# A change to a kernel

A Trainium2 kernel in Tile. Each change is traced through the code before it is run; then its result is given, and at the end why.

## The reference

~~~python
import jax, jax.numpy as jnp
from jax import lax
import numpy as np
D_MODEL = 2048
BATCH = 1
SEQ = 512
DEPTH = 1
D_MIX = D_MODEL
GM_WIDTH = D_MIX // 2
LRU_WIDTH = D_MIX - GM_WIDTH
CHUNK = 128
GM_HEADS = 8
GM_HEAD_DIM = GM_WIDTH // GM_HEADS
LRU_HEADS = 8
LRU_BLOCK = LRU_WIDTH // LRU_HEADS
LRU_CONV = 4
LRU_C = 8.0
FFN_MULT = 3
D_FF = FFN_MULT * D_MODEL
FFN_CONV = 3
IN_COLS = 2 * GM_WIDTH + 2 * LRU_WIDTH
RMS_EPS = 1e-6
LN_EPS = 1e-5
kernel_name = "hymba_style_gmlp_rglru_convffn"
def _rmsnorm(x, g):
    xf = x.astype(jnp.float32)
    y = xf * lax.rsqrt(jnp.mean(xf * xf, axis=-1, keepdims=True) + RMS_EPS)
    return (y * g.astype(jnp.float32)).astype(x.dtype)
def _layernorm(x, g, b):
    xf = x.astype(jnp.float32)
    mu = jnp.mean(xf, axis=-1, keepdims=True)
    xc = xf - mu
    y = xc * lax.rsqrt(jnp.mean(xc * xc, axis=-1, keepdims=True) + LN_EPS)
    return (y * g.astype(jnp.float32) + b.astype(jnp.float32)).astype(x.dtype)
def _causal_dwconv(x, w, b):
    k_width = w.shape[0]
    s = x.shape[1]
    xp = jnp.pad(x, ((0, 0), (k_width - 1, 0), (0, 0)))
    y = b
    for k in range(k_width):
        y = y + xp[:, k:k + s] * w[k]
    return y
def _spatial_gating(z, v_g, v_b, ws, bs):
    u, v = jnp.split(z, 2, axis=-1)
    v = _layernorm(v, v_g, v_b)
    bsz, s, _ = v.shape
    vc = v.reshape(bsz, s // CHUNK, CHUNK, GM_HEADS, GM_HEAD_DIM)
    mask = jnp.tril(jnp.ones((CHUNK, CHUNK), dtype=bool))
    w = jnp.where(mask[None], ws, jnp.zeros((), ws.dtype))
    mixed = jnp.einsum('hts,bcshd->bcthd', w, vc) + bs.T[None, None, :, :, None]
    return u * mixed.reshape(bsz, s, GM_WIDTH)
def _lru_combine(left, right):
    a1, b1 = left
    a2, b2 = right
    return a1 * a2, a2 * b1 + b2
def _rg_lru(x, wa, ba, wx, bx, lam):
    bsz, s, w = x.shape
    xh = x.reshape(bsz, s, LRU_HEADS, LRU_BLOCK)
    r = jax.nn.sigmoid(jnp.einsum('bshi,hij->bshj', xh, wa) + ba).reshape(bsz, s, w)
    i = jax.nn.sigmoid(jnp.einsum('bshi,hij->bshj', xh, wx) + bx).reshape(bsz, s, w)
    log_a = -LRU_C * r.astype(jnp.float32) * jax.nn.softplus(-lam.astype(jnp.float32))
    a = jnp.exp(log_a)
    mult = jnp.sqrt(-jnp.expm1(2.0 * log_a))
    b = mult * (i * x).astype(jnp.float32)
    _, h = lax.associative_scan(_lru_combine, (a, b), axis=1)
    return h.astype(x.dtype)
def setup_inputs(seed: int = 0) -> dict:
    key = jax.random.key(seed)
    ks = jax.random.split(key, 24)
    f32 = jnp.float32
    L = DEPTH
    def nrm(k, shape, scale):
        return jax.random.normal(k, shape, f32) * scale
    x = jax.random.normal(ks[0], (BATCH, SEQ, D_MODEL), f32)
    norm1_g = 1.0 + nrm(ks[1], (L, D_MODEL), 0.05)
    w_in = nrm(ks[2], (L, D_MODEL, IN_COLS), D_MODEL ** -0.5)
    gm_v_g = 1.0 + nrm(ks[3], (L, GM_WIDTH), 0.05)
    gm_v_b = nrm(ks[4], (L, GM_WIDTH), 0.02)
    gm_ws = nrm(ks[5], (L, GM_HEADS, CHUNK, CHUNK), CHUNK ** -0.5)
    gm_bs = 1.0 + nrm(ks[6], (L, GM_HEADS, CHUNK), 0.1)
    lru_conv_w = nrm(ks[7], (L, LRU_CONV, LRU_WIDTH), LRU_CONV ** -0.5)
    lru_conv_b = nrm(ks[8], (L, LRU_WIDTH), 0.02)
    lru_wa = nrm(ks[9], (L, LRU_HEADS, LRU_BLOCK, LRU_BLOCK), LRU_BLOCK ** -0.5)
    lru_ba = nrm(ks[10], (L, LRU_HEADS, LRU_BLOCK), 0.02)
    lru_wx = nrm(ks[11], (L, LRU_HEADS, LRU_BLOCK, LRU_BLOCK), LRU_BLOCK ** -0.5)
    lru_bx = nrm(ks[12], (L, LRU_HEADS, LRU_BLOCK), 0.02)
    a_c = jax.random.uniform(ks[13], (L, LRU_WIDTH), f32, 0.9, 0.999)
    a_base = a_c ** (1.0 / LRU_C)
    lru_lambda = jnp.log(a_base) - jnp.log1p(-a_base)
    gm_out_g = 1.0 + nrm(ks[14], (L, GM_WIDTH), 0.05)
    lru_out_g = 1.0 + nrm(ks[15], (L, LRU_WIDTH), 0.05)
    w_out = nrm(ks[16], (L, D_MIX, D_MODEL), D_MIX ** -0.5)
    norm2_g = 1.0 + nrm(ks[17], (L, D_MODEL), 0.05)
    ffn_w_up = nrm(ks[18], (L, D_MODEL, 2 * D_FF), D_MODEL ** -0.5)
    ffn_conv_w = nrm(ks[19], (L, FFN_CONV, 2 * D_FF), FFN_CONV ** -0.5)
    ffn_conv_b = nrm(ks[20], (L, 2 * D_FF), 0.02)
    ffn_w_down = nrm(ks[21], (L, D_FF, D_MODEL), D_FF ** -0.5)
    final_g = 1.0 + nrm(ks[22], (D_MODEL,), 0.05)
    return {
        "x": x, "norm1_g": norm1_g, "w_in": w_in,
        "gm_v_g": gm_v_g, "gm_v_b": gm_v_b, "gm_ws": gm_ws, "gm_bs": gm_bs,
        "lru_conv_w": lru_conv_w, "lru_conv_b": lru_conv_b,
        "lru_wa": lru_wa, "lru_ba": lru_ba, "lru_wx": lru_wx, "lru_bx": lru_bx,
        "lru_lambda": lru_lambda, "gm_out_g": gm_out_g, "lru_out_g": lru_out_g,
        "w_out": w_out, "norm2_g": norm2_g, "ffn_w_up": ffn_w_up,
        "ffn_conv_w": ffn_conv_w, "ffn_conv_b": ffn_conv_b, "ffn_w_down": ffn_w_down,
        "final_g": final_g,
    }
def reference(x, norm1_g, w_in, gm_v_g, gm_v_b, gm_ws, gm_bs, lru_conv_w, lru_conv_b,
              lru_wa, lru_ba, lru_wx, lru_bx, lru_lambda, gm_out_g, lru_out_g, w_out,
              norm2_g, ffn_w_up, ffn_conv_w, ffn_conv_b, ffn_w_down, final_g):
    for l in range(DEPTH):
        h = _rmsnorm(x, norm1_g[l])
        p = jnp.einsum('bsd,de->bse', h, w_in[l])
        z_gm = p[..., :2 * GM_WIDTH]
        g_lru = p[..., 2 * GM_WIDTH:2 * GM_WIDTH + LRU_WIDTH]
        x_lru = p[..., 2 * GM_WIDTH + LRU_WIDTH:]
        y_gm = _spatial_gating(jax.nn.gelu(z_gm), gm_v_g[l], gm_v_b[l], gm_ws[l], gm_bs[l])
        xr = _causal_dwconv(x_lru, lru_conv_w[l], lru_conv_b[l])
        y_lru = _rg_lru(xr, lru_wa[l], lru_ba[l], lru_wx[l], lru_bx[l], lru_lambda[l])
        y_lru = y_lru * jax.nn.gelu(g_lru)
        y = jnp.concatenate([_rmsnorm(y_gm, gm_out_g[l]), _rmsnorm(y_lru, lru_out_g[l])], axis=-1)
        x = x + jnp.einsum('bse,ed->bsd', y, w_out[l])
        h = _rmsnorm(x, norm2_g[l])
        up = jnp.einsum('bsd,df->bsf', h, ffn_w_up[l])
        up = _causal_dwconv(up, ffn_conv_w[l], ffn_conv_b[l])
        gate, val = jnp.split(up, 2, axis=-1)
        x = x + jnp.einsum('bsf,fd->bsd', jax.nn.gelu(gate) * val, ffn_w_down[l])
    return _rmsnorm(x, final_g)
_drawn_inputs = setup_inputs
def setup_inputs(seed=0):
    import zlib
    import numpy as np
    out = dict(_drawn_inputs(seed))
    spreads = {}
    factors = {'gm_v_g': 3.986, 'gm_v_b': 23.824, 'lru_ba': 24.114, 'lru_bx': 8.0, 'ffn_conv_b': 4.751}
    for name, (base, spread) in spreads.items():
        noise = np.random.default_rng([zlib.crc32(name.encode()), seed]).standard_normal(out[name].shape)
        drawn = base * np.exp(spread * noise) if base else spread * noise
        out[name] = __import__('jax').numpy.asarray(drawn.astype(out[name].dtype))
    for name, factor in factors.items():
        out[name] = (out[name] * factor).astype(out[name].dtype)
    return out
~~~

## The kernel

This version passes the check below.

~~~python
from contextlib import ExitStack
import concourse.bass as bass
import concourse.tile as tile
from concourse import mybir
from concourse._compat import with_exitstack
from concourse.masks import make_identity
F32 = mybir.dt.float32
F32R = mybir.dt.float32r
I32 = mybir.dt.int32
AF = mybir.ActivationFunctionType
ALU = mybir.AluOpType
P = 128
S = 512
D = 2048
KT = D // P
NS = S // P
NH = 8
RMS_EPS = 1e-6
LN_EPS = 1e-5
LOG2E = 1.4426950408889634
LN2_HI = 0.693359375
LN2_LO = -2.12194440e-4
V_N1 = 0
V_CW = V_N1 + 16
V_CB = V_CW + 32
V_BA = V_CB + 8
V_BX = V_BA + 8
V_LAM = V_BX + 8
V_GG = V_LAM + 8
V_LG = V_GG + 8
V_N2 = V_LG + 8
V_FW = V_N2 + 16
V_FB = V_FW + 288
V_END = V_FB + 96
B_U, B_V, B_G, B_X = 0, 2, 4, 6
NG = 12
NP = 24
CHUNKS = [range(0, 8), range(8, 16), range(16, 22)]
TAIL = 22
SLOTS = {1: (6, 5), 2: (4, 4), 3: (0, 6), 4: (5, 0), 5: (2, 2), 6: (1, 1), 7: (3, 3)}
ORDER = (1, 2, 6, 5, 3, 7, 4)
AHEAD = 600
EVAC = 150
def made_units():
    n_up = 24 * 8
    starts = [n_up + 4 * (c[0] - CHUNKS[0][0]) for c in CHUNKS]
    whole = list(range(8))
    for c, s in zip(CHUNKS, starts):
        whole += range(s - 8, s + len(c))
    end = starts[-1] + 4 * len(CHUNKS[-1])
    return whole, [u for u in range(n_up, end) if u not in whole]
@with_exitstack
def hybrid_block(ctx: ExitStack, tc: tile.TileContext, x, xT, w_in, w_out, w_up, w_dn, w_m4, w_m2, w_dl, wab, wsT, vec, bs, vgb, fg, out):
    nc = tc.nc
    const = ctx.enter_context(tc.tile_pool(name="const", bufs=1))
    def pool(name, side, bufs=1):
        return tc.alloc_tile_pool(name=name, bufs=bufs, side=side, reuse_waits="tile")
    def psum(name, bufs):
        return tc.alloc_tile_pool(name=name, bufs=bufs, space=bass.MemoryType.PSUM, reuse_waits="tile")
    rp = pool("rp", "right", 4)
    mx = pool("mx", "right")
    wp = pool("wp", "right")
    tp = pool("tp", "left")
    pp = psum("pp", 8)
    def bank():
        return pp.tile([P, S], F32, name="ps", tag="ps")
    def tmp(name, n=S):
        return tp.tile([P, S + 4], F32, name=name, tag="t", bufs=15)[:, 0:n]
    vc = const.tile([P, V_END], F32, name="vc")
    with tc.high_priority(offset=2000):
        nc.scalar.dma_start(vc[:, 0:V_CW], vec[:, 0:V_CW])
    zeros = tmp("zeros", P)
    nc.vector.memset(zeros, 0.0)
    warm = bank()
    for _ in range(8):
        nc.tensor.matmul(warm[:, 0:P], lhsT=zeros, rhs=zeros, start=True, stop=True)
    table = const.tile([P, 1], F32, name="table")
    nc.scalar.activation(table, zeros[:, 0:1], AF.Gelu_apprx_tanh)
    ident = const.tile([P, P], F32, name="ident")
    make_identity(nc, ident)
    tiny = const.tile([P, 1], F32, name="tiny")
    nc.gpsimd.memset(tiny, 1e-36)
    ones = const.tile([P, 1], F32, name="ones")
    nc.gpsimd.memset(ones, 1.0)
    def col(at):
        return vc[:, at:at + 1]
    def split(h, l, src):
        nc.scalar.copy(h, src)
        nc.vector.tensor_tensor(l, src, h.bitcast(F32), ALU.subtract)
    def split_scaled(h, l, src, g):
        nc.scalar.activation(h, src, AF.Identity, scale=g)
        nc.vector.scalar_tensor_tensor(l, src, g, h.bitcast(F32), ALU.mult, ALU.subtract)
    def wchunk(src, with_row=None):
        parts = []
        with tc.high_priority(offset=AHEAD):
            raw = wp.tile([P, 4, 512], F32, name="wraw", tag="wraw", bufs=2)
            srcv = src.rearrange("p (a b) -> p a b", a=4)
            if with_row is None:
                nc.sync.dma_start(raw, srcv)
            for i in range(2):
                h = wp.tile([P, 2, 512], F32R, name="wh", tag="wh", bufs=3)
                l = wp.tile([P, 2, 512], F32R, name="wl", tag="wl", bufs=3)
                if with_row is None:
                    split(h, l, raw[:, 2 * i:2 * i + 2])
                else:
                    for kk in range(2):
                        split_rows, squares, width = with_row(2 * i + kk)
                        cuts = range(0, 512, width)
                        for c in cuts:
                            nc.sync.dma_start(raw[:, 2 * i + kk, c:c + width], srcv[:, 2 * i + kk, c:c + width])
                        split_rows()
                        for c in cuts:
                            split(h[:, kk, c:c + width], l[:, kk, c:c + width], raw[:, 2 * i + kk, c:c + width])
                        squares()
                parts.append((h, l))
        return parts
    def mm3(ps, a, b, start, stop):
        ah, al = a
        bh, bl = b
        nc.tensor.matmul(ps, lhsT=ah, rhs=bh, start=start, stop=False)
        nc.tensor.matmul(ps, lhsT=ah, rhs=bl, start=False, stop=False)
        nc.tensor.matmul(ps, lhsT=al, rhs=bh, start=False, stop=stop)
    def sl(pair, *idx):
        return tuple(t[idx] for t in pair)
    def cols(pair, i):
        return tuple(t[:, i * P:(i + 1) * P] for t in pair)
    def project(w, block, act, channel_major, between=None, with_row=None):
        ps = [bank() for _ in range(4)]
        def load(kc):
            return wchunk(w[block, kc], with_row and (lambda kk: with_row(kc * 4 + kk)))
        ahead = load(0)
        for kc in range(4):
            parts = ahead
            for i, wt in enumerate(parts):
                for kk in range(2):
                    k = kc * 4 + i * 2 + kk
                    for j in range(4):
                        if channel_major:
                            a, b = sl(wt, slice(None), kk, slice(j * P, (j + 1) * P)), act[k]
                        else:
                            a, b = cols(act[k], j), sl(wt, slice(None), kk, slice(None))
                        mm3(ps[j], a, b, k == 0, k == KT - 1)
            if kc < 3:
                ahead = load(kc + 1)
            if between is not None:
                between(kc)
        return ps
    def add_square(acc, y, first):
        if first:
            nc.scalar.activation(acc, y, AF.Square)
        else:
            sq = tmp("sq")
            nc.scalar.activation(sq, y, AF.Square)
            nc.vector.tensor_tensor(acc, acc, sq, ALU.add)
    def rsqrt(dst, v):
        n = v.shape[-1]
        y = mx.tile([P, n], F32, name="rs_y", tag="rs_y", bufs=2)
        t = mx.tile([P, n], F32, name="rs_t", tag="rs_t", bufs=2)
        p = mx.tile([P, n], F32, name="rs_p", tag="rs_p", bufs=2)
        nc.vector.tensor_scalar(t.bitcast(I32), v.bitcast(I32), 1, None, ALU.logical_shift_right)
        nc.vector.tensor_scalar(y.bitcast(I32), t.bitcast(I32), -1.0, float(0x5F3759DF), ALU.mult, ALU.add)
        nc.vector.scalar_tensor_tensor(t, y, -0.5, y, ALU.mult, ALU.mult)
        nc.vector.tensor_tensor(t, t, v, ALU.mult)
        nc.vector.scalar_tensor_tensor(y, t, 1.5, y, ALU.add, ALU.mult)
        nc.vector.tensor_tensor(t, y, y, ALU.mult)
        nc.vector.tensor_tensor(t, t, v, ALU.mult)
        nc.vector.tensor_scalar(p, t, 0.375, -1.25, ALU.mult, ALU.add)
        nc.vector.tensor_tensor(t, t, p, ALU.mult)
        nc.vector.scalar_tensor_tensor(dst, t, 1.875, y, ALU.add, ALU.mult)
    def rms_rstd(dst, sums, width, n):
        m = sums.shape[-1]
        v = mx.tile([P, n], F32, name="rms_v", tag="rms_v", bufs=2)
        if m > 1:
            nc.vector.tensor_reduce(v, sums, mybir.AxisListType.X, ALU.add)
            sums = v
        else:
            sums = sums[:, :, 0]
        nc.vector.tensor_scalar(v, sums, 1.0 / width, RMS_EPS, ALU.mult, ALU.add)
        rsqrt(dst, v)
    def channel_rstd(dst, sq, width):
        ps = bank()
        for st in range(NS):
            nc.tensor.matmul(ps[:, st:st + 1], lhsT=sq[:, st * P:(st + 1) * P], rhs=ones, start=True, stop=True)
        rms_rstd(dst, ps[:, 0:NS].rearrange("p (a b) -> p a b", b=1), width, NS)
    def along_free(dst, r):
        ps = bank()
        for st in range(NS):
            b = mx.tile([P, P], F32, name="rb", tag="rb", bufs=2)
            nc.vector.tensor_copy(b, r[:, st:st + 1].to_broadcast([P, P]))
            nc.tensor.transpose(ps[:, st * P:(st + 1) * P], b, ident)
        nc.vector.tensor_copy(dst, ps)
    yl = pool("yl", "left")
    yraw = yl.tile([P, NH, S], F32, name="yraw")
    xp = pool("xp", "left")
    xg = []
    sqx = mx.tile([P, S], F32, name="sqs")
    rstd1 = const.tile([P, NS], F32, name="rstd1")
    rstd1b = mx.tile([P, S], F32, name="rstdb")
    def norm1(kc):
        if kc == 1:
            nc.sync.dma_start(vc[:, V_CW:V_END], vec[:, V_CW:V_END])
        elif kc == 2:
            channel_rstd(rstd1, sqx, D)
        elif kc == 3:
            along_free(rstd1b, rstd1)
    def load_rows(k):
        upto = k + 1 if k < 4 else min(KT, 4 + (k - 3) * 3 // 2)
        first = len(xg)
        rows = [tmp("xt") for _ in range(first, upto)]
        for n, xt in enumerate(rows):
            nc.sync.dma_start(xt, xT[:, first + n])
            xg.append(tuple(xp.tile([P, S], F32R, name=f"xg{c}", tag=f"xg{c}", bufs=KT) for c in "hl"))
        def split_rows():
            for n, xt in enumerate(rows):
                split_scaled(*xg[first + n], xt, col(V_N1 + first + n))
        def squares():
            for n, xt in enumerate(rows):
                add_square(sqx, xt, first + n == 0)
        return split_rows, squares, 512 if k else 256
    E = mybir.EngineType
    with tc.manual_schedule(engines={E.SP, E.Activation, E.DVE}):
        px0 = project(w_in, B_X, xg, True, norm1, load_rows)
    def small(name):
        return const.tile([P, NH], F32, name=name)
    lam = vc[:, V_LAM:V_LAM + 8]
    nl, nx, nr, ne, c2 = small("nl"), small("nx"), small("nr"), small("ne"), small("c2")
    nc.vector.tensor_scalar(nl, lam, -1.0, 0.0, ALU.mult, ALU.max)
    nc.vector.tensor_scalar(nx, lam, -1.0, None, ALU.mult)
    nc.vector.tensor_tensor(nx, nx, lam, ALU.min)
    nc.vector.tensor_scalar(nx, nx, -87.0, None, ALU.max)
    nc.vector.tensor_scalar(ne, nx, LOG2E, 12582912.0, ALU.mult, ALU.add)
    nc.vector.tensor_scalar(ne, ne, 12582912.0, None, ALU.subtract)
    nc.vector.scalar_tensor_tensor(nr, ne, -LN2_HI, nx, ALU.mult, ALU.add)
    nc.vector.scalar_tensor_tensor(nr, ne, -LN2_LO, nr, ALU.mult, ALU.add)
    nc.vector.tensor_scalar(c2, nr, 1.0 / 5040, None, ALU.mult)
    for f in (720, 120, 24, 6, 2, 1):
        nc.vector.scalar_tensor_tensor(c2, c2, 1.0 / f, nr, ALU.add, ALU.mult)
    nc.vector.tensor_scalar(nx.bitcast(I32), ne, 127.0, 8388608.0, ALU.add, ALU.mult)
    nc.vector.scalar_tensor_tensor(ne, c2, 1.0, nx, ALU.add, ALU.mult)
    nc.vector.tensor_scalar(nr, ne, 2.0, None, ALU.add)
    nc.vector.reciprocal(nr, nr)
    nc.vector.tensor_tensor(nr, ne, nr, ALU.mult)
    nc.vector.tensor_tensor(nx, nr, nr, ALU.mult)
    nc.vector.tensor_scalar(c2, nx, 1.0 / 15, None, ALU.mult)
    for f in (13, 11, 9, 7, 5, 3):
        nc.vector.scalar_tensor_tensor(c2, c2, 1.0 / f, nx, ALU.add, ALU.mult)
    nc.vector.scalar_tensor_tensor(c2, c2, 1.0, nr, ALU.add, ALU.mult)
    nc.vector.scalar_tensor_tensor(c2, c2, 2.0, nl, ALU.mult, ALU.add)
    nc.vector.tensor_scalar(c2, c2, 4.0, None, ALU.mult)
    def padded(ps, scale, pad):
        t = tmp("pad", S + 4)
        nc.gpsimd.memset(t[:, 0:pad], 0.0)
        with tc.high_priority(offset=EVAC):
            nc.vector.tensor_tensor(t[:, pad:pad + S], ps, scale, ALU.mult)
        return t
    def taps(dst, t, width, at, step, bias):
        nc.scalar.activation(dst, t[:, width - 1:width - 1 + S], AF.Identity, bias=bias, scale=col(at + (width - 1) * step))
        for i in range(width - 2, -1, -1):
            nc.vector.scalar_tensor_tensor(dst, t[:, i:i + S], col(at + i * step), dst, ALU.mult, ALU.add)
    def lru_in(ps, half):
        xr4 = rp.tile([P, 4, S], F32, name="xr4", tag="r")
        rows = [padded(ps[j], rstd1b, 3) for j in range(4)]
        for j in range(4):
            e = half * 4 + j
            taps(xr4[:, j], rows[j], 4, V_CW + e, 8, col(V_CB + e))
        return xr4
    ga = {}
    def load_gate(e):
        raw = tmp("graw", 2 * P).rearrange("p (a b) -> p a b", a=2)
        nc.gpsimd.dma_start(raw, wab[e])
        ga[e] = tuple(xp.tile([P, 2, P], F32R, name=f"ga{n}", tag=f"ga{n}", bufs=4) for n in "hl")
        split(*ga[e], raw)
    def gate_rows(xr4, j):
        pair = tuple(yl.tile([P, S], F32R, name=f"xr{n}", tag=f"xr{n}", bufs=2) for n in "hl")
        split(*pair, xr4[:, j])
        return pair
    def lru_gate(pair, xr4, t4, half, j):
        e = half * 4 + j
        gates = []
        for n in range(2):
            ps = bank()
            mm3(ps, sl(ga[e], slice(None), n, slice(None)), pair, True, True)
            t = tmp("gate")
            nc.scalar.activation(t, ps, AF.Sigmoid, bias=col((V_BA, V_BX)[n] + e))
            gates.append(t)
        nc.scalar.activation(t4[:, j], gates[0], AF.Tanh, scale=c2[:, e:e + 1])
        nc.vector.tensor_tensor(xr4[:, j], gates[1], xr4[:, j], ALU.mult)
    sqs = sqx
    def lru_roots(t4):
        roots = [tmp("root") for _ in range(4)]
        for j in range(4):
            nc.scalar.activation(roots[j], t4[:, j], AF.Sqrt, bias=tiny)
        return roots
    def lru_scan(ix4, t4, roots, half, j):
        t, s, b = t4[:, j], roots[j], ix4[:, j]
        p = tmp("p")
        nc.scalar.activation(p, t, AF.Identity, bias=1.0)
        q = tmp("q")
        nc.vector.reciprocal(q, s)
        nc.vector.tensor_tensor(q, q, t, ALU.mult)
        nc.vector.tensor_tensor(q, q, s, ALU.add)
        nc.vector.tensor_tensor(b, b, q, ALU.mult)
        nc.vector.reciprocal(s, p)
        nc.vector.tensor_tensor(b, b, s, ALU.mult)
        nc.vector.scalar_tensor_tensor(t, t, 1.0, s, ALU.subtract, ALU.mult, reverse0=True)
        nc.vector.tensor_tensor_scan(yraw[:, half * 4 + j], t, b, 0.0, ALU.mult, ALU.add)
    def lru_out(gl, half, j):
        y = yraw[:, half * 4 + j]
        nc.vector.tensor_tensor(y, y, gl[j], ALU.mult)
        add_square(sqs, y, half + j == 0)
    def gelu_gate(ps):
        gl = []
        for j in range(4):
            g = tmp("g")
            with tc.high_priority(offset=EVAC):
                nc.vector.tensor_tensor(g, ps[j], rstd1b, ALU.mult)
            nc.scalar.activation(g, g, AF.Gelu_apprx_tanh)
            gl.append(g)
        return gl
    def gates_of(xr4, half):
        t4 = rp.tile([P, 4, S], F32, name="t4", tag="r")
        pairs = [gate_rows(xr4, 0)]
        def step(kc):
            if kc < 3:
                pairs.append(gate_rows(xr4, kc + 1))
            lru_gate(pairs[kc], xr4, t4, half, kc)
        return t4, step
    load_gate(0)
    xr0 = lru_in(px0, 0)
    t0, step0 = gates_of(xr0, 0)
    def in_x1(kc):
        load_gate(1 + kc)
        step0(kc)
    px1 = project(w_in, B_X + 1, xg, True, in_x1)
    xr1 = lru_in(px1, 1)
    roots0 = lru_roots(t0)
    def in_g0(kc):
        if kc < 3:
            load_gate(5 + kc)
        if kc % 2 == 0:
            lru_scan(xr0, t0, roots0, 0, kc // 2)
    gl0 = gelu_gate(project(w_in, B_G, xg, True, in_g0))
    t1, step1 = gates_of(xr1, 1)
    def in_g1(kc):
        step1(kc)
        if kc < 2:
            lru_scan(xr0, t0, roots0, 0, 2 + kc)
        else:
            for j in (2 * kc - 4, 2 * kc - 3):
                lru_out(gl0, 0, j)
    gl1 = gelu_gate(project(w_in, B_G + 1, xg, True, in_g1))
    roots1 = lru_roots(t1)
    def in_v(i, kc):
        if kc % 2 == 0:
            lru_scan(xr1, t1, roots1, 1, 2 * i + kc // 2)
        else:
            lru_out(gl1, 1, 2 * i + kc // 2)
    def gelu_rows(b, between):
        ps = project(w_in, b, xg, False, between)
        t = rp.tile([P, NS, S], F32, name="uv", tag="r")
        for st in range(NS):
            nc.scalar.activation(t[:, st], ps[st], AF.Gelu_apprx_tanh, scale=rstd1[:, st:st + 1])
        return t
    vv = [gelu_rows(B_V + i, lambda kc: in_v(i, kc)) for i in range(2)]
    bn = const.tile([P, NS, 2, 6], F32, name="bn")
    mv = const.tile([P, NS, 2], F32, name="mv")
    rv = const.tile([P, NS], F32, name="rv")
    vvar = const.tile([P, NS], F32, name="vvar")
    for st in range(NS):
        for i in range(2):
            nc.vector.bn_stats(bn[:, st, i], vv[i][:, st])
        nc.vector.bn_aggr(mv[:, st], bn[:, st].rearrange("p a b -> p (a b)"))
    nc.vector.tensor_scalar(vvar, mv[:, :, 1], LN_EPS, None, ALU.add)
    rsqrt(rv, vvar)
    vgb_t = [[tmp("vgb") for _ in range(2)] for _ in range(2)]
    for a in range(2):
        for i in range(2):
            nc.gpsimd.dma_start(vgb_t[a][i], vgb[a:a + 1, i * 512:(i + 1) * 512].broadcast_to([P, 512]))
    for i in range(2):
        for st in range(NS):
            t = vv[i][:, st]
            nc.vector.tensor_scalar(t, t, mv[:, st, 0:1], rv[:, st:st + 1], ALU.subtract, ALU.mult)
            nc.vector.tensor_tensor(t, t, vgb_t[0][i], ALU.mult)
            nc.vector.tensor_tensor(t, t, vgb_t[1][i], ALU.add)
    uu = []
    for i in range(2):
        ps = project(w_in, B_U + i, xg, True)
        t = rp.tile([P, 4, S], F32, name="uu", tag="r")
        for j in range(4):
            nc.vector.tensor_tensor(t[:, j], ps[j], rstd1b, ALU.mult)
            nc.scalar.activation(t[:, j], t[:, j], AF.Gelu_apprx_tanh)
        uu.append(t)
    xp.release()
    yg = pool("yg", "right")
    ygm = [tuple(yg.tile([P, S], F32R, name=f"ygm{n}", tag=f"ygm{n}", bufs=NH) for n in "hl") for _ in range(NH)]
    vp = pool("vp", "right")
    sqg = vp.tile([P, S], F32, name="sqg")
    ylru = []
    for e in range(NH):
        if e < 2:
            pair = tuple(yl.tile([P, S], F32R, name=f"xr{n}", tag=f"xr{n}", bufs=2) for n in "hl")
        else:
            pair = tuple(vp.tile([P, S], F32R, name=f"ylru{n}", tag=f"ylru{n}", bufs=NH - 2) for n in "hl")
        split_scaled(*pair, yraw[:, e], col(V_LG + e))
        ylru.append(pair)
    ws = vp.tile([P, NH, P], F32, name="ws")
    nc.gpsimd.dma_start(ws, wsT.rearrange("p (h t) -> p h t", h=NH))
    nc.gpsimd.affine_select(ws, ws, pattern=[[0, NH], [1, P]], compare_op=ALU.is_ge, fill=0.0, base=0, channel_multiplier=-1)
    bsb = vp.tile([P, NH, P], F32, name="bsb")
    nc.gpsimd.dma_start(bsb.rearrange("p h t -> p (h t)"), bs.broadcast_to([P, NH * P]))
    x2 = [None] * 4
    rstd_l = const.tile([P, NS], F32, name="rstd_l")
    rstd_g = const.tile([P, NS], F32, name="rstd_g")
    def out_proj(d, half, ysrc, rstd, x_in, between=None):
        ps = [bank() for _ in range(NS)]
        for c in range(2):
            parts = wchunk(w_out[d, half * 2 + c])
            for i, wt in enumerate(parts):
                for kk in range(2):
                    e = c * 4 + i * 2 + kk
                    for st in range(NS):
                        mm3(ps[st], cols(ysrc[e], st), sl(wt, slice(None), kk, slice(None)), e == 0, e == NH - 1)
            if between is not None:
                between(c)
        for st in range(NS):
            nc.vector.scalar_tensor_tensor(x_in[:, st], ps[st], rstd[:, st:st + 1], x_in[:, st], ALU.mult, ALU.add)
    def load_x(d):
        t = rp.tile([P, NS, 512], F32, name="x2", tag="r")
        nc.gpsimd.dma_start(t, x.rearrange("(st p) d -> p st d", p=P)[:, :, d * 512:(d + 1) * 512])
        return t
    def spatial(i):
        for j in range(4):
            h = i * 4 + j
            ps = bank()
            for c in range(NS):
                nc.tensor.matmul(ps[:, c * P:(c + 1) * P], lhsT=vv[i][:, c, j * P:(j + 1) * P], rhs=ws[:, h], start=True, stop=True)
            y = uu[i][:, j]
            m = tmp("mix")
            nc.vector.tensor_tensor(m.rearrange("p (c t) -> p c t", c=NS), ps.rearrange("p (c t) -> p c t", c=NS), bsb[:, h:h + 1].broadcast_to([P, NS, P]), ALU.add)
            nc.vector.tensor_tensor(y, y, m, ALU.mult)
            split_scaled(*ygm[h], y, col(V_GG + h))
            add_square(sqg, y, h == 0)
    def lru_norm(c):
        if c == 0:
            channel_rstd(rstd_l, sqs, 1024)
        spatial(c)
    x2[0] = load_x(0)
    out_proj(0, 1, ylru, rstd_l, x2[0], lru_norm)
    for d in range(1, 4):
        x2[d] = load_x(d)
        out_proj(d, 1, ylru, rstd_l, x2[d], lambda c: channel_rstd(rstd_g, sqg, 1024) if (d, c) == (3, 0) else None)
    vp.release()
    yl.release()
    ss2 = const.tile([P, NS, 4], F32, name="ss2")
    x2d = [tc.dram_tile([P, NS, 512], F32, name=f"x2d{d}") for d in range(4)]
    ad = [tc.dram_tile([P, 4, 256], F32, name=f"ad{i}") for i in range(NP)]
    def squares2(d):
        nc.gpsimd.dma_start(x2d[d], x2[d])
        for st in range(NS):
            sq = pools["t"].tile([P, S], F32, name="sq", tag="sq", bufs=2)
            nc.scalar.activation(sq, x2[d][:, st], AF.Square, accum_out=ss2[:, st, d:d + 1])
    tp.release()
    wq = pool("wq", "left", 3)
    pools = {"t": pool("ts", "right")}
    def slots(name, n=8):
        return wq.tile([P, n, 256], F32, name=name, tag=name)
    class Weights:
        def __init__(self, src, made=None):
            self.src, self.made = src, made
        def load(self):
            self.q = q = slots("q")
            if self.made is None:
                nc.sync.dma_start(q[:, 4:8], self.src)
            else:
                nc.sync.dma_start(q[:, 4 - self.made.shape[1]:4], self.made)
                nc.sync.dma_start(q[:, 4:7], self.src[:, 0:3])
        def sums(self):
            q = self.q
            if self.made is None:
                nc.vector.tensor_tensor(q[:, 2:4], q[:, 5:7], q[:, 7:8].broadcast_to([P, 2, 256]), ALU.add)
            elif self.made.shape[1] == 4:
                return
            nc.vector.tensor_tensor(q[:, 1], q[:, 2], q[:, 6], ALU.add)
            nc.vector.tensor_tensor(q[:, 0], q[:, 1], q[:, 4], ALU.add)
        def pair(self):
            self.hl = tuple(wq.tile([P, 7, 256], F32R, name=f"w{n}", tag=f"w{n}") for n in "hl")
            split(*self.hl, self.q[:, 0:7])
    act = {}
    class Acts:
        def __init__(self, m, src=None, fill=None):
            self.m, self.src, self.fill = m, src, fill
        def load(self):
            self.q = slots("q")
            if self.fill is None:
                nc.sync.dma_start(self.q[:, 4:8], self.src)
            else:
                self.fill(self.q)
        def sums(self):
            q = self.q
            nc.vector.tensor_tensor(q[:, 2:4], q[:, 7:8].broadcast_to([P, 2, 256]), q[:, 5:7], ALU.subtract)
            nc.vector.tensor_tensor(q[:, 1], q[:, 6], q[:, 2], ALU.subtract)
            nc.vector.tensor_tensor(q[:, 0], q[:, 4], q[:, 1], ALU.subtract)
        def pair(self):
            self.hl = act_tiles(self.m, [P, 7, 256])
            split(*self.hl, self.q[:, 0:7])
            act[self.m] = self.hl
            if self.fill is not None and self.m in (2, 4):
                scale_rows(1 + self.m // 2)
    class Plain:
        def __init__(self, srcs, out):
            self.srcs, self.out = srcs, out
        def load(self):
            self.q = slots("q")
            n = 8 // len(self.srcs)
            for i, src in enumerate(self.srcs):
                nc.sync.dma_start(self.q[:, i * n:(i + 1) * n], src)
        def sums(self):
            pass
        def pair(self):
            self.hl = [self.out(i) for i in range(2)]
            for i, hl in enumerate(self.hl):
                split(*hl, self.q[:, 4 * i:4 * i + 4].rearrange("p a b -> p (a b)"))
    stream = []
    halves = []
    place, a_place = {}, {}
    done = [0, 0, 0]
    def rest_of_loads():
        while halves:
            halves.pop(0)()
    def prepare(upto, last=None):
        last = len(stream) - 1 if last is None else last
        for n in range(done[2], upto + 1):
            for i, step, ahead in ((0, "load", 1), (1, "sums", 1), (2, "pair", 0), (0, "load", 2)):
                for k in range(done[i], min(n + ahead, last) + 1):
                    if step == "sums":
                        rest_of_loads()
                    getattr(stream[k], step)()
                    done[i] = k + 1
    ups = [(g, v) for g in range(NG) for v in range(2)]
    units = [(w_up[g + NG * v, m], m) for g, v in ups for m in range(8)]
    starts = []
    made = {}
    for c in CHUNKS:
        starts.append(len(units))
        units += [(w_dn[n, p], p - c[0]) for n in range(4) for p in c]
    n_up = starts[0]
    whole, halved = made_units()
    rows = {}
    for k, u in enumerate(whole):
        t = tc.dram_tile([P, 4, 256], F32, name=f"made{u}")
        made[u], rows[u] = t, [
            (t.rearrange("(a b) c d -> a (b c d)", b=2), w_m4[k, 0:512].rearrange("(a b) c -> a (b c)", b=8)),
            (t.rearrange("(a b) c d -> a (b c d)", b=2), w_m4[k, 512:1024].rearrange("(a b) c -> a (b c)", b=8)),
            (t[:, 0:2], w_m4[k, 1024:1280].rearrange("(p a) c -> p a c", p=P)),
            (t[:, 0], w_m4[k, 1280:1408]),
        ]
    for k, u in enumerate(halved):
        t = tc.dram_tile([P, 2, 256], F32, name=f"made{u}")
        view = t.rearrange("(a b) c d -> a (b c d)", b=4)
        made[u], rows[u] = t, [(view, w_m2[k, i * 256:i * 256 + 256].rearrange("(a b) c -> a (b c)", b=8)) for i in range(2)]
    to_make = []
    order = sorted(rows)
    for i in range(8, len(order), 4):
        group = order[i:i + 4]
        to_make += [(r, *rows[u][r]) for r in range(4) for u in group if r < len(rows[u])]
    start_make = [(r, *rows[u][r]) for r in range(4) for u in order[:8]]
    def make(todo, n):
        for _ in range(min(n, len(todo))):
            r, dst, src = todo.pop(0)
            how = {"accum_op": ALU.add} if r else {}
            nc.gpsimd.dma_start(dst, src, max_dma_last_dim=8192, **how)
    make(start_make, len(start_make))
    def act_tiles(m, shape):
        a = pools["a2" if m == 7 else "a1"]
        return tuple(a.tile(shape, F32R, name=f"a{n}{m}", tag=f"a{n}{m}") for n in "hl")
    def scale_rows(d):
        for st in range(NS):
            t = x2[d][:, st]
            if d < 2:
                nc.vector.tensor_scalar(t, t, rstd2[:, st:st + 1], None, ALU.mult)
            else:
                nc.scalar.mul(t, t, rstd2[:, st:st + 1])
    def from_rows(m):
        def turn(q, kk):
            k = 2 * m + kk
            ps = pools["tr"].tile([P, S], F32, name="tr", tag="tr")
            for st in range(NS):
                nc.tensor.transpose(ps[:, st * P:(st + 1) * P], x2[k // 4][:, st, (k % 4) * P:(k % 4 + 1) * P], ident)
            at = 4 if kk else 6
            nc.scalar.activation(q[:, at:at + 2].rearrange("p a b -> p (a b)"), ps, AF.Identity, scale=col(V_N2 + k))
            if kk and m == 7:
                mx.release()
                rp.release()
                pools["a2"] = pool("a2", "left")
                pools["t"] = pool("tu", "right")
        def fill(q):
            turn(q, 0)
            halves.append(lambda: turn(q, 1))
        return fill
    spread = (0, 1, 3, 4, 6, 7, 9, 10)
    after = {}
    for m in range(8):
        after.setdefault(max(2, m), []).append(Acts(m, fill=from_rows(m)))
    for c, s in zip(CHUNKS, starts):
        for i, p in enumerate(c):
            after.setdefault(s - 8 + spread[i] + 3, []).append(Acts(i, src=ad[p]))
    def half_tiles(d):
        if d < 3:
            return lambda i: act_tiles(2 * d + i, [P, 1024])
        return lambda i: tuple(wq.tile([P, 1024], F32R, name=f"w{n}", tag=f"w{n}") for n in "hl")
    last_a = Plain([ad[TAIL], ad[TAIL + 1]], lambda i: act_tiles(6 + i, [P, 1024]))
    DORD = (2, 0, 1, 3)
    last_w = [Plain([w_dl[d].rearrange("p (a b) -> p a b", a=8)], half_tiles(i)) for i, d in enumerate(DORD)]
    for u, (src, _) in enumerate(units):
        place[u] = len(stream)
        stream.append(Weights(src, made.get(u)))
        for a in after.get(u, ()):
            if a.fill is not None:
                a_place[a.m] = len(stream)
            stream.append(a)
        if u == len(units) - 5:
            stream.append(last_a)
        if u == len(units) - 2:
            stream.append(last_w[0])
    stream += last_w[1:]
    def ready(u):
        if u < 7:
            return a_place[u + 1 if u else 0]
        n = len(units)
        return place[u + 3] - 1 if u + 3 < n else place[n - 1] + max(0, u - n + 2)
    for d in range(4):
        if d == 3:
            prepare(place[2], place[2])
        out_proj(d, 0, ygm, rstd_g, x2[d], lambda c: squares2(d - 1) if d and c == 0 else None)
    squares2(3)
    rstd2 = const.tile([P, NS], F32, name="rstd2")
    rms_rstd(rstd2, ss2, D, NS)
    scale_rows(0)
    pools["t"].release()
    yg.release()
    wp.release()
    pp.release()
    pools["a1"] = pool("a1", "left")
    pools["tr"] = psum("tr", 1)
    pools["ps"] = psum("q0", 7)
    ctx.enter_context(tc.manual_schedule())
    idle = pools["tr"].tile([P, S], F32, name="tr", tag="tr")
    for _ in range(40):
        nc.tensor.matmul(idle[:, 0:256], lhsT=stream[0].hl[0][:, 0, 0:P], rhs=stream[0].hl[0][:, 1], start=True, stop=True)
    first = a_place[0]
    stream[first].load()
    rest_of_loads()
    stream[first].sums()
    scale_rows(1)
    stream[first].pair()
    stream[first + 1].load()
    rest_of_loads()
    stream[first + 1].sums()
    stream[first + 1].pair()
    stream[first + 2].load()
    done[:] = [first + 3, first + 2, first + 2]
    def qbank():
        return pools["ps"].tile([P, S], F32, name="qs", tag="qs")
    def product(q, p, a, w, up, first, last):
        sa, sb = SLOTS[p]
        if first:
            q[p] = qbank().rearrange("p (t n) -> p t n", t=2)
        for t in range(2):
            s, r = ((w, sb), (a, sa)) if up else ((a, sa), (w, sb))
            sh, slo = (h[:, s[1], t * P:(t + 1) * P] for h in s[0])
            rh, rlo = (h[:, r[1]] for h in r[0])
            for n, (x_, y_) in enumerate(((sh, rh), (sh, rlo), (slo, rh))):
                nc.tensor.matmul(q[p][:, t], lhsT=x_, rhs=y_, start=first and t == 0 and n == 0, stop=last and t == 1 and n == 2, skip_group_check=True)
    lazy = {}
    def later(step, f):
        lazy.setdefault(step, []).append(f)
    def t_tile(name, shape, bufs=1):
        return pools["t"].tile(shape, F32, name=name, tag=name, bufs=bufs)
    def flat(q):
        return q.rearrange("p t n -> p (t n)")
    def combine(q, c1, c11, c12, c21, c22):
        tt = nc.vector.tensor_tensor
        nc.scalar.copy(c1, q[1])
        tt(c11, c1, q[2], ALU.add)
        v, w = t_tile("v", [P, 2, 256]), t_tile("w", [P, 2, 256])
        tt(v, q[6], c1, ALU.subtract)
        tt(w, q[5], v, ALU.add)
        tt(c12, w, q[3], ALU.add)
        tt(c22, w, q[7], ALU.add)
        tt(v, v, q[7], ALU.add)
        tt(c21, q[4], v, ALU.subtract)
    gates = {}
    def up_block(g, val, u0):
        q = {}
        for m in range(8):
            prepare(ready(u0 + m))
            for p in ORDER:
                product(q, p, act[m], stream[place[u0 + m]].hl, True, m == 0, m == 7)
                if p == 6:
                    rest_of_loads()
            make(to_make, 2)
            if m == 7 and u0 == 0:
                pads[:] = [t_tile(f"pad{n}", [P, 2, S + 2]) for n in range(2)]
                for t in pads:
                    nc.gpsimd.memset(t[:, :, 0:2], 0.0)
            for f in lazy.pop(u0 + m, ()):
                f()
        c1 = t_tile("c1", [P, 2, 256])
        lo, hi = slice(2, 258), slice(258, 514)
        combine(q, c1, pads[0][:, :, lo], pads[1][:, :, lo], pads[0][:, :, hi], pads[1][:, :, hi])
        if u0 == 0:
            pools["ps"].release()
            pools["tr"].release()
            pools["ps"] = psum("q1", 8)
        def tap(n, j, f):
            if val:
                dst = t_tile("cv", [P, 2, S])if j == 0 else cvs[n]
                cvs[n] = dst
            else:
                if j == 0:
                    gates[n] = t_tile("gate", [P, 2, S], 2)
                dst = gates[n]
            nc.scalar.activation(dst[:, j], pads[n][:, j, 2:2 + S], AF.Identity, bias=col(V_FB + f), scale=col(V_FW + 2 * 96 + f))
        def rest(n, j, f):
            dst = (cvs if val else gates)[n][:, j]
            for i in (1, 0):
                nc.vector.scalar_tensor_tensor(dst, pads[n][:, j, i:i + S], col(V_FW + i * 96 + f), dst, ALU.mult, ALU.add)
            if val:
                gate = gates[n][:, j]
                nc.vector.tensor_tensor(gate, gate, dst, ALU.mult)
                at = 0 if j else 2
                nc.gpsimd.dma_start(ad[2 * g + n][:, at:at + 2], gate.rearrange("p (a b) -> p a b", a=2))
        def gelu(n, j):
            t = gates[n][:, j]
            nc.scalar.activation(t, t, AF.Gelu_apprx_tanh)
        cvs = {}
        at = u0 + 8
        for i, (n, j) in enumerate(((1, 0), (1, 1), (0, 0), (0, 1))):
            f = 48 * val + 4 * g + 2 * n + j
            step = at + (0, 1, 3, 4)[i]
            later(step, lambda n=n, j=j, f=f: tap(n, j, f))
            later(step + 1, lambda n=n, j=j, f=f: rest(n, j, f))
            if not val:
                later(step + 2, lambda n=n, j=j: gelu(n, j))
    pads = []
    for b, (g, val) in enumerate(ups):
        up_block(g, val, 8 * b)
    ss3 = const.tile([P, NS, 5], F32, name="ss3")
    xs = {}
    def down_block(ci, n, u0):
        tt = nc.vector.tensor_tensor
        size = len(CHUNKS[ci])
        q = {}
        for m in range(size):
            prepare(ready(u0 + m))
            if m == (6 if u0 == n_up else 1):
                if u0 == n_up:
                    pools["t"].release()
                    pools["x"] = pool("tx", "right")
                xs[n] = pools["x"].tile([P, NS, 512], F32, name="xs", tag="xs", bufs=2)
                nc.gpsimd.dma_start(xs[n], x2d[n])
            for p in ORDER:
                product(q, p, act[m], stream[place[u0 + m]].hl, False, m == 0, m == size - 1)
            for f in lazy.pop(u0 + m, ()):
                f()
        X = xs[n]
        X11, X12, X21, X22 = X[:, 0:2, 0:256], X[:, 0:2, 256:512], X[:, 2:4, 0:256], X[:, 2:4, 256:512]
        c1, c6, c5, c7 = (pools["x"].tile([P, 2, 256], F32, name="cc", tag="cc", bufs=4) for _ in range(4))
        nc.scalar.copy(c1, q[1])
        tt(X11, X11, q[2], ALU.add)
        nc.scalar.copy(c6, q[6])
        nc.scalar.copy(c5, q[5])
        tt(X12, X12, q[3], ALU.add)
        nc.scalar.copy(c7, q[7])
        tt(X21, X21, q[4], ALU.add)
        steps = [
            lambda: tt(X11, X11, c1, ALU.add),
            lambda: tt(c6, c6, c1, ALU.subtract),
            lambda: tt(c5, c5, c6, ALU.add),
            lambda: tt(X12, X12, c5, ALU.add),
            lambda: tt(c6, c6, c7, ALU.add),
            lambda: tt(X21, X21, c6, ALU.subtract),
            lambda: tt(c5, c5, c7, ALU.add),
            lambda: tt(X22, X22, c5, ALU.add),
        ]
        if u0 + size == len(units):
            prepare(len(stream) - 2)
            for f in steps:
                f()
            prepare(len(stream) - 1)
            return
        at = u0 + size
        for i in range(4):
            later(at + i, steps[2 * i])
            later(at + i, steps[2 * i + 1])
        if ci < 2 or n < 2:
            later(at + 3, lambda: nc.gpsimd.dma_start(x2d[n], X))
    for ci, s in enumerate(starts):
        for n in range(4):
            down_block(ci, n, s + n * len(CHUNKS[ci]))
    for n in range(2):
        xs[n] = slots("q").rearrange("p a b -> p (a b)").rearrange("p (a b) -> p a b", a=NS)
        nc.sync.dma_start(xs[n], x2d[n])
    fgt = [wq.tile([P, n * 512], F32, name=f"fg{t}", tag=f"w{t}") for t, n in (("h", 3), ("l", 1))]
    fgb = {}
    for i, d in enumerate(DORD):
        fgb[d] = fgt[0][:, i * 512:(i + 1) * 512] if i < 3 else fgt[1]
        nc.gpsimd.dma_start(fgb[d], fg[:, d * 512:(d + 1) * 512].broadcast_to([P, 512]))
    part = const.tile([P, NS], F32, name="part")
    for st in range(NS):
        last_rows = st == NS - 1
        pieces = [(i, d, 0, 512) for i, d in enumerate(DORD)]
        if last_rows:
            pieces[3:] = [(3, 3, 0, 256), (3, 3, 256, 512)]
        for n, (i, d, lo, hi) in enumerate(pieces):
            ps = qbank()[:, 0:hi - lo]
            for f in range(4):
                at = (0 if f % 2 else 1024 // 2) + st * P
                a = sl(last_a.hl[f // 2], slice(None), slice(at, at + P))
                w = sl(last_w[i].hl[f // 2], slice(None), slice(f % 2 * 512 + lo, f % 2 * 512 + hi))
                mm3(ps, a, w, f == 0, f == 3)
            t = xs[d][:, st, lo:hi]
            nc.vector.tensor_tensor(t, t, ps, ALU.add)
            sq = pools["x"].tile([P, 512], F32, name="sq", tag="cc", bufs=4)
            nc.scalar.activation(sq[:, 0:hi - lo], t, AF.Square, accum_out=ss3[:, st, n:n + 1])
            if last_rows and n < 3:
                nc.gpsimd.tensor_tensor(t, t, fgb[d][:, lo:hi], ALU.mult)
            if n == len(pieces) - 2:
                nc.vector.tensor_reduce(part[:, st:st + 1], ss3[:, st:st + 1, 0:n + 1], mybir.AxisListType.X, ALU.add)
                nc.vector.tensor_scalar(part[:, st:st + 1], part[:, st:st + 1], 1.0 / D, RMS_EPS, ALU.mult, ALU.add)
        v, y, u, r = (const.tile([P, 1], F32, name=f"r3{c}", tag=f"r3{c}", bufs=2) for c in "vyur")
        nc.scalar.activation(y, ss3[:, st, n:n + 1], AF.Sqrt, bias=part[:, st:st + 1], scale=1.0 / D)
        nc.vector.tensor_scalar(v, ss3[:, st, n:n + 1], 1.0 / D, part[:, st:st + 1], ALU.mult, ALU.add)
        nc.vector.reciprocal(y, y)
        nc.vector.scalar_tensor_tensor(u, y, -0.5, y, ALU.mult, ALU.mult)
        nc.vector.tensor_tensor(u, u, v, ALU.mult)
        nc.vector.scalar_tensor_tensor(r, u, 1.5, y, ALU.add, ALU.mult)
        order = [3, 0, 4, 1, 2] if last_rows else range(4)
        for n in order:
            _, d, lo, hi = pieces[n]
            t = xs[d][:, st, lo:hi]
            if not last_rows or n >= 3:
                nc.vector.scalar_tensor_tensor(t, t, r, fgb[d][:, lo:hi], ALU.mult, ALU.mult)
            elif n % 2:
                nc.vector.tensor_scalar(t, t, r, None, ALU.mult)
            else:
                nc.scalar.mul(t, t, r)
            eng = nc.scalar if last_rows and n % 2 == 0 else nc.sync
            eng.dma_start(out[st * P:(st + 1) * P, d * 512 + lo:d * 512 + hi], t)
    for p in (pools["x"], pools["ps"], pools["a2"], pools["a1"], wq):
        p.release()
def kernel(**inputs):
    import numpy as np
    import concourse.bacc as bacc
    from concourse.bass_utils import run_bass_kernel_spmd
    def c(a):
        return np.ascontiguousarray(a)
    i = {k: np.asarray(v) for k, v in inputs.items()}
    x = i["x"][0]
    def rows(a):
        return a.reshape(-1, P).T
    def quarters(w):
        b = w.reshape(-1, 2, P, w.shape[1] // 512, 2, 256).transpose(3, 0, 2, 4, 1, 5)
        return c(np.stack([b[:, :, :, 0, 1], b[:, :, :, 0, 0], b[:, :, :, 1, 1], b[:, :, :, 1, 0]], axis=3))
    w_up, w_dn = quarters(i["ffn_w_up"][0]), quarters(i["ffn_w_down"][0][:TAIL * 2 * P])
    units = [w_up[g + NG * v, m] for g in range(NG) for v in range(2) for m in range(8)]
    units += [w_dn[n, p] for ch in CHUNKS for n in range(4) for p in ch]
    whole, halved = made_units()
    def made(us, lists):
        return c(np.stack([np.concatenate([units[u][:, list(q)].reshape(-1, 256) for q in lists]) for u in us]))
    vec = np.concatenate(
        [rows(i["norm1_g"][0])]
        + [rows(i["lru_conv_w"][0, k]) for k in range(4)]
        + [rows(i["lru_conv_b"][0]), rows(i["lru_ba"][0].reshape(-1)), rows(i["lru_bx"][0].reshape(-1)), rows(i["lru_lambda"][0])]
        + [rows(i["gm_out_g"][0]), rows(i["lru_out_g"][0]), rows(i["norm2_g"][0])]
        + [rows(i["ffn_conv_w"][0, k]) for k in range(3)]
        + [rows(i["ffn_conv_b"][0])],
        axis=1,
    )
    arrays = {
        "x": c(x),
        "xT": c(x.T.reshape(KT, P, S).transpose(1, 0, 2)),
        "w_in": c(i["w_in"][0].reshape(4, 4, P, 8, 512).transpose(3, 0, 2, 1, 4)).reshape(8, 4, P, 2048),
        "w_out": c(i["w_out"][0].reshape(4, 4, P, 4, 512).transpose(3, 0, 2, 1, 4)).reshape(4, 4, P, 2048),
        "w_up": w_up,
        "w_dn": w_dn,
        "w_m4": made(whole, [(0, 2, 1, 2), (3, 3, 3, 3), (1, 1), (2,)]),
        "w_m2": made(halved, [(1, 2), (3, 3)]),
        "w_dl": c(i["ffn_w_down"][0][TAIL * 2 * P:].reshape(4, P, 4, 512).transpose(2, 1, 0, 3)).reshape(4, P, 2048),
        "wab": c(np.stack([i["lru_wa"][0], i["lru_wx"][0]], axis=2)),
        "wsT": c(i["gm_ws"][0].transpose(2, 0, 1)).reshape(P, 1024),
        "vec": c(vec),
        "bs": c(i["gm_bs"][0]).reshape(1, 1024),
        "vgb": c(np.stack([i["gm_v_g"][0], i["gm_v_b"][0]])),
        "fg": c(i["final_g"]).reshape(1, D),
    }
    nc = bacc.Bacc("TRN2", target_bir_lowering=False, num_devices=1)
    args = [nc.dram_tensor(n, a.shape, mybir.dt.from_np(a.dtype), kind="ExternalInput").ap() for n, a in arrays.items()]
    args.append(nc.dram_tensor("out", (S, D), F32, kind="ExternalOutput").ap())
    with tile.TileContext(nc) as tc:
        hybrid_block(tc, *args)
    r = run_bass_kernel_spmd(nc, [arrays], core_ids=[0])
    return r.results[0]["out"].reshape(1, S, D)
~~~

## The check

Each version is built for the chip and then run in the instruction-level simulator with its race detector on. The run must end, and the outputs must be finite and agree with the reference within bounds. A version can fail by a data race, a semaphore race, a deadlock, NaN or inf, wrong values, a read of memory that it has not written, or a refusal by the build. The simulator fills memory that was never written with NaN and refuses most reads of bytes that still belong to an earlier tile. Tile gives a tile its slot at its first write; tiles of one tag take their slots in the order in which the code first writes them, while other ready work may be reordered; a deadlock over slots is found when the kernel is built.

## Change 1, to the kernel above

~~~diff
--- before.py
+++ after.py
@@ -46,9 +46,8 @@
     starts = [n_up + 4 * (c[0] - CHUNKS[0][0]) for c in CHUNKS]
     whole = list(range(8))
     for c, s in zip(CHUNKS, starts):
-        whole += range(s - 8, s + len(c))
-    end = starts[-1] + 4 * len(CHUNKS[-1])
-    return whole, [u for u in range(n_up, end) if u not in whole]
+        whole += range(max(s - 8, n_up), s + len(c))
+    return whole, list(range(n_up - 8, n_up))
 @with_exitstack
 def hybrid_block(ctx: ExitStack, tc: tile.TileContext, x, xT, w_in, w_out, w_up, w_dn, w_m4, w_m2, w_dl, wab, wsT, vec, bs, vgb, fg, out):
     nc = tc.nc
@@ -444,6 +443,8 @@
         if c == 0:
             channel_rstd(rstd_l, sqs, 1024)
         spatial(c)
+    in_order = ExitStack()
+    in_order.enter_context(tc.manual_schedule(engines={E.Pool}))
     x2[0] = load_x(0)
     out_proj(0, 1, ylru, rstd_l, x2[0], lru_norm)
     for d in range(1, 4):
@@ -548,28 +549,33 @@
     rows = {}
     for k, u in enumerate(whole):
         t = tc.dram_tile([P, 4, 256], F32, name=f"made{u}")
-        made[u], rows[u] = t, [
-            (t.rearrange("(a b) c d -> a (b c d)", b=2), w_m4[k, 0:512].rearrange("(a b) c -> a (b c)", b=8)),
-            (t.rearrange("(a b) c d -> a (b c d)", b=2), w_m4[k, 512:1024].rearrange("(a b) c -> a (b c)", b=8)),
-            (t[:, 0:2], w_m4[k, 1024:1280].rearrange("(p a) c -> p a c", p=P)),
-            (t[:, 0], w_m4[k, 1280:1408]),
+        flat = t.rearrange("(a b) c d -> a (b c d)", b=2)
+        first, second = (w_m4[k, i:i + 512].rearrange("(a b) c -> a (b c)", b=8) for i in (0, 512))
+        made[u], rows[u] = t, [[(flat[h], src[h]) for h in (slice(0, 32), slice(32, 64))] for src in (first, second)] + [
+            [(t[:, 0:2], w_m4[k, 1024:1280].rearrange("(p a) c -> p a c", p=P))],
+            [(t[:, 0], w_m4[k, 1280:1408])],
         ]
     for k, u in enumerate(halved):
         t = tc.dram_tile([P, 2, 256], F32, name=f"made{u}")
         view = t.rearrange("(a b) c d -> a (b c d)", b=4)
-        made[u], rows[u] = t, [(view, w_m2[k, i * 256:i * 256 + 256].rearrange("(a b) c -> a (b c)", b=8)) for i in range(2)]
-    to_make = []
-    order = sorted(rows)
-    for i in range(8, len(order), 4):
-        group = order[i:i + 4]
-        to_make += [(r, *rows[u][r]) for r in range(4) for u in group if r < len(rows[u])]
-    start_make = [(r, *rows[u][r]) for r in range(4) for u in order[:8]]
+        made[u], rows[u] = t, [[(view, w_m2[k, i * 256:i * 256 + 256].rearrange("(a b) c -> a (b c)", b=8))] for i in range(2)]
+    def in_turn(us):
+        todo = []
+        for a, b in zip(us + [None], [None] + us):
+            for u, r in ((a, 0), (b, 2), (a, 1), (b, 3)):
+                if u is not None and r < len(rows[u]):
+                    todo += [(r, dst, src) for dst, src in rows[u][r]]
+        return todo
     def make(todo, n):
         for _ in range(min(n, len(todo))):
             r, dst, src = todo.pop(0)
             how = {"accum_op": ALU.add} if r else {}
             nc.gpsimd.dma_start(dst, src, max_dma_last_dim=8192, **how)
-    make(start_make, len(start_make))
+    order = sorted(rows)
+    to_make = in_turn(order[8:])
+    n_make = len(to_make)
+    make(start_make := in_turn(order[:8]), len(start_make))
+    in_order.close()
     def act_tiles(m, shape):
         a = pools["a2" if m == 7 else "a1"]
         return tuple(a.tile(shape, F32R, name=f"a{n}{m}", tag=f"a{n}{m}") for n in "hl")
@@ -698,7 +704,7 @@
                 product(q, p, act[m], stream[place[u0 + m]].hl, True, m == 0, m == 7)
                 if p == 6:
                     rest_of_loads()
-            make(to_make, 2)
+            make(to_make, len(to_make) - n_make + n_make * (u0 + m + 1) // (n_up - 8))
             if m == 7 and u0 == 0:
                 pads[:] = [t_tile(f"pad{n}", [P, 2, S + 2]) for n in range(2)]
                 for t in pads:
~~~

### Trace

1. The hunks in order.
- Hunk 1, `made_units`: new `whole` and `halved` lists. It touches the DRAM tiles `made{u}`, the host arrays `w_m4` and `w_m2`, and `made.get(u)` in `Weights`.
- Hunk 2: opens `tc.manual_schedule(engines={E.Pool})` before `load_x(0)`.
- Hunk 3: rows 0 and 1 of a whole unit become two DMAs each, `in_turn` reorders the DMAs, and `in_order.close()` follows the start group.
- Hunk 4: the number of `make` DMAs per up step.

2. The lists, by hand. `n_up` = 192 and `starts` = 192, 224, 256. The kernel's own `starts` agree: 192, 192 + 32, 224 + 32.
- Old: whole = 0..7, 184..199, 216..231, 248..261. Halved = 200..215, 232..247, 262..279.
- New: chunk 0 gives `range(192, 200)`, chunk 1 gives 216..231, chunk 2 gives `range(248, 262)`. Whole has 8 + 8 + 16 + 14 = 46 units. Halved = 184..191.
- The lists do not overlap. Host and kernel both call `made_units()` and enumerate in the same order, so index `k` matches: `w_m4` is [46, 1408, 256] and `w_m2` is [8, 512, 256].

3. Units 200..215, 232..247 and 262..279 now have `made` None. Does that path give the same seven slots for down weights? `load` writes `q[:, 4:8]` = src0..src3. `sums` writes q2 = q5 + q7 = src1 + src3, q3 = q6 + q7 = src2 + src3, q1 = q2 + q6, q0 = q1 + q4. The whole lists `(0,2,1,2), (3,3,3,3), (1,1), (2,)` land in slots 0..3:
- slot 0 = 0 + 3 + 1 + 2
- slot 1 = 2 + 3 + 1
- slot 2 = 1 + 3
- slot 3 = 2 + 3

These equal q0..q3 term for term. `w_dn[n, p]` comes from the same `quarters` and has shape [P, 4, 256], matching `q[:, 4:8]`. Only the summation order differs, in fp32. All of `q[:, 0:7]` is written before `pair` reads it.

4. Units 184..191 are up units that now take the halved path. `load` writes `q[:, 2:4]` from `made` and `q[:, 4:7]` from `src[:, 0:3]`. Lists `(1, 2), (3, 3)` give q2 = 1 + 3 and q3 = 2 + 3. In `sums`, `made.shape[1]` is 2, so no return, and q1, q0 are formed from q2, q6, q4. `q[:, 7]` is unwritten and unread on this path.

5. The split rows. `flat` is [64, 2048] (128 × 4 × 256 / 64). `w_m4[k, 0:512]` with `b=8` is also [64, 2048]. `h` = `slice(0, 32)` and `slice(32, 64)` cut both sides alike, so the halves are disjoint and cover the tile. 2048 fp32 is 8192 bytes. `r` is the row index, so both halves of row 0 are plain writes and both halves of row 1 accumulate. The local `first` and `flat` are rebound later (`first = a_place[0]`, `def flat(q)`), after the tuples are built.

6. `in_turn`, first trips for `order[:8]`. Pairs are (0, None), (1, 0), ..., (None, 7).
- Trip 1: unit 0 row 0, unit 0 row 1.
- Trip 2: unit 1 row 0, unit 0 row 2, unit 1 row 1, unit 0 row 3.
- Last: unit 7 rows 2 and 3.

Each unit gets rows 0, 1, 2, 3 in order, once each: 6 DMAs per whole unit, 48 in the start group. For a halved unit, `r < len(rows[u])` drops rows 2 and 3. At the pair (192, 191): 192 row 0, nothing for 191, 192 row 1. The plain write always precedes the first accumulate, so no accumulate reads unwritten bytes.

7. The accumulates now sit closer together; on trip 1 row 1 directly follows row 0. The Trainium skill page "DMA: Bandwidth & Descriptors" states that two DMAs on one queue are not ordered, and that an accumulating DMA beside another access of the same bytes needs the earlier DMA's semaphore. Queue order therefore proves nothing here. The order comes from the destination being a `tc.dram_tile`, whose accesses Tile tracks: row 1 half 0 overlaps row 0 half 0, and rows 2 and 3 (`t[:, 0:2]`, `t[:, 0]`) overlap both halves. Each gets a dependency on the earlier writers. The same page makes accumulate legal on the GpSimd queue, which `make` uses.

8. The walrus call. In `make(start_make := in_turn(order[:8]), len(start_make))` the arguments are evaluated left to right, so the length is 48 before any pop. This is still traced before `prepare(place[2], place[2])`, which first reads `made0`.

9. The pacing. `order[8:]` holds 8 halved and 38 whole units: `n_make` = 16 + 228 = 244. With step s = `u0 + m`, the amount issued so far is `n_make - len(to_make)`, so the argument is `244 * (s + 1) // 184` minus that.
- s = 0: target 1.
- s = 1: target 2.
- s = 91: target 122.
- s = 183: target 244, list empty.
- Later steps: `min(n, 0)` issues nothing.

Is any made tile loaded in trace order before its last row? At step u, `prepare(ready(u))` pairs up to `place[u + 3] - 1` and loads two entries further, to `place[u + 3] + 1`, at most unit u + 4. Unit 184 is loaded at step 180 at the earliest; its two DMAs lie in the first four entries, issued by step 3. The last entries belong to unit 261 and are issued at step 183, while at step 183 loads reach unit 187 at most. Unit 192 occupies entries 17 to 26, issued by about step 19. Every load follows its writes.

10. The Pool-ordered region. Pool's sequence is: `load_x(0..3)`, then the 48 start DMAs. `spatial` has no Pool instruction, and `squares2` is only defined inside the region. Can program order on Pool close a cycle? `load_x(d)` takes a slot of tag `r` with 4 buffers. Allocations run xr0, t0, xr1, t1, vv0, vv1, uu0, uu1, then x2[0..3]. At `load_x(0)` in trace order, vv0, vv1, uu0 and uu1 are all live until `spatial`, which the code writes after `load_x(0)`. So the DMA waits for a slot freed by `spatial(0)`. `spatial(0)` needs `ws`, `bsb`, the PE, DVE and ScalarE. `ws`, `affine_select` and `bsb` are Pool work traced before the region, not dependent on `x2`. They are ready while `load_x(0)` lacks a slot.

11. Does `spatial` need anything behind `load_x(0)`? It runs in `between`, before the `scalar_tensor_tensor` that reads `x_in`. Banks: `out_proj` holds 4 of 8, and `spatial` and `channel_rstd` cycle the other 4, freed by DVE reads. `wchunk` uses the sync queue. `spatial(0)` frees vv0 and uu0, `spatial(1)` frees vv1 and uu1, so all four loads get slots. For their data the start DMAs wait only on one another, and they now queue behind `load_x(3)`. No cycle results. The body of `manual_schedule` is not printed, including how it treats `vp.release()`, `yl.release()` and `tp.release()` inside the region; no verdict is drawn from it.

12. Space. SBUF and PSUM tiles are unchanged. DRAM tiles fall from 104 to 54.

13. Weighing. Values match on all three weight paths, every made tile is complete before its load, and the Pool order has no cycle on the printed lines. The riskiest new access is the row 1 accumulate directly behind row 0 of the same half tile. It is closed by `t = tc.dram_tile(...)` with the overlapping `flat[h]` destination. The remaining exposure is a build-time deadlock from the Pool-ordered region. The forecast is a pass.

Verdict before the run: it passes the check (chance of passing: 82 in 100).

### Result

The version passed the check. It also gave the right result on a Trainium2 chip.

## Why change 1 passed

A near version produced NaN or inf:

~~~text
NonfiniteError: made0_3491 has 131072 nan elements, 100%
~~~

From that version to this one:

~~~diff
--- before.py
+++ after.py
@@ -444,4 +444,6 @@
             channel_rstd(rstd_l, sqs, 1024)
         spatial(c)
+    in_order = ExitStack()
+    in_order.enter_context(tc.manual_schedule(engines={E.Pool}))
     x2[0] = load_x(0)
     out_proj(0, 1, ylru, rstd_l, x2[0], lru_norm)
@@ -573,5 +575,6 @@
     to_make = in_turn(order[8:])
     n_make = len(to_make)
-    start_make = in_turn(order[:8])
+    make(start_make := in_turn(order[:8]), len(start_make))
+    in_order.close()
     def act_tiles(m, shape):
         a = pools["a2" if m == 7 else "a1"]
~~~

The weakest place is the start group: `made0` to `made7` must be written before `Weights.load` reads them with `nc.sync.dma_start(q[:, 4 - self.made.shape[1]:4], self.made)`. The first such read comes from `prepare(place[2], place[2])`. The line that keeps it right is `make(start_make := in_turn(order[:8]), len(start_make))`: Python builds the list of 8 × 6 = 48 DMAs, takes its length, and `make` issues all of them ahead of that read.

The near version has only `start_make = in_turn(order[:8])`. The list is built and no printed line issues it; the paced call drains `to_make`, which covers `order[8:]`. The message names `made0_3491` with 131072 NaN elements, 100%, and 128 × 4 × 256 = 131072 is the whole tile, so no row landed. The rule comes from the code (a list of DMAs does nothing until `make` runs) and from the check, where the simulator fills memory that was never written with NaN. On a chip units 0 to 7 would take weight slots 0 to 3 from stale DRAM (not run).

Among the rows, Tile's tracking of the `tc.dram_tile` orders the accumulates. The Trainium skill page "DMA: Bandwidth & Descriptors" says that one queue does not order two DMAs, so queue order could not serve. Whether the `make` call passes without the Pool-ordered region is not run.

The trace in hindsight. The forecast was right. Step 8 decided it: all 48 start DMAs are traced before `prepare(place[2], place[2])`. Steps 3, 4 and 9 closed the values and the pacing.

Step 9 words one range loosely, right only as a span: "Unit 192 occupies entries 17 to 26". After the 16 halved entries, its rows 0 and 1 are entries 17 to 20, row 2 is entry 23 and row 3 is entry 26, between entries of unit 193; the bound 26 and the conclusion stand, with entry 26 issued at step 19. Step 13 is wrong to put the row 1 accumulate "directly behind row 0 of the same half tile": `in_turn` issues both halves of row 0 before row 1, so the other half's DMA lies between them; row 1 directly follows row 0 on the same bytes only for the halved units. Step 12's 104 and 54 count the `made{u}` tiles alone; the 4 `x2d` and 24 `ad` DRAM tiles come on top.

Step 11 rested on the unprinted `manual_schedule`; the pass settles its deadlock doubt. Step 7 rested on Tile tracking DRAM tiles, which the run without a race report supports.

To carry over. When a change rebuilds a deferred list of DMAs that fill DRAM tiles, check that every list still has a call that issues all of it, and that the call is traced before the first load of each tile.
